# Two-layer token trunk: SSD, HGRN and gated MLPs with split-precision matmuls

A Trainium2 kernel in Tile, and a series of changes to it. Each change is traced through the code, then its result is given.

The kernel carries 512 tokens through an SSD layer, a gated MLP, an HGRN layer and a second gated MLP, with layer norms between them. The fp32 operands of the projections are split into a high and a low F32R part, and `mm3` adds three TensorE products in a PSUM bank. Several large products run as seven-product block schemes, and the weight sums of some are formed early on VectorE and parked in DRAM tensors such as `pre_h`. Generators such as `sums_early`, `block_product` and `background` interleave this side work with the main loops, so the number of `next` calls decides how much of it is issued. Tiles come from pools with a fixed number of slots per tag, and the scheduler derives the waits from the accesses.

## The inputs

The reference program's inputs, by name, type and shape:

~~~text
x: float32 [1, 512, 1024]
p: float32 [2, 1, 512, 256]
ssd_w_in: float32 [1, 1024, 5152]
ssd_conv_w: float32 [1, 4, 3072]
ssd_conv_b: float32 [1, 3072]
ssd_dt_bias: float32 [1, 32]
ssd_a_log: float32 [1, 32]
ssd_d: float32 [1, 32]
ssd_norm_w: float32 [1, 2048]
ssd_w_out: float32 [1, 2048, 1024]
hgrn_w_in: float32 [1, 1024, 4096]
hgrn_lower_bounds: float32 [1, 1024]
hgrn_norm_w: float32 [1, 128]
hgrn_w_out: float32 [1, 1024, 1024]
ln_g: float32 [2, 2, 1024]
ln_b: float32 [2, 2, 1024]
mlp_w1: float32 [2, 1024, 4096]
mlp_w2: float32 [2, 4096, 1024]
ple_w_proj: float32 [2, 256, 1024]
ple_w_gate: float32 [2, 1024, 1024]
~~~

## The kernel

This version passes the check below. Parts that the changes do not touch are left out, as marked.

~~~python
from contextlib import ExitStack, nullcontext
import numpy as np
import concourse.bass as bass
from concourse import mybir
from concourse._compat import with_exitstack
F32 = mybir.dt.float32
F32R = mybir.dt.float32r
U8 = mybir.dt.uint8
AF = mybir.ActivationFunctionType
ALU = mybir.AluOpType
PSUM = bass.MemoryType.PSUM
P = 128
T = 512
NCH = 4
D = 1024
DI = 2048
NG = 4
FF = 4096
PLE = 256
ALPHA = 4.0 ** 0.25
EPS = 1e-5
LEAD = 100
RAWS = 3
FIRST = 1000
SOON = 40
TURN = 200
PERIODS = ("TTTTTTTT",) + 2 * ("TTQTQTQTQTQTQTQ",) + ("TTTQTQTQTQTQTQQ", "QQQQQQQ")
SUMS = (60, 300, 300, 300)
JOBS = "q0 s0 q1 s1 q2 q3 b0 q4 q5 q6 q7 b1 o".split()
LEADIN = 6.0
GAPS = (6.0, 12.0, 10.0, 10.0), (13.0, 9.5, 9.5, 9.5), (10.0, 10.0, 10.0, 10.0), (14.0, 5.0, 4.0, 3.5), (3.0, 2.0, 2.5, 0.0)
CONSTS = dict(ident=P, triu=P, eps=1, convw=96, convb=24, dskip=16, snw=16, dtc=2, hlb=8, hnw=1)
@with_exitstack
def trunk(ctx: ExitStack, tc, a):
    nc = tc.nc
    pool = lambda name, bufs, **kw: ctx.enter_context(tc.tile_pool(name=name, bufs=bufs, **kw))
    cpool = pool("consts", 1)
    raws = pool("raws", RAWS)
    whip = pool("whip", 6)
    wlop = pool("wlop", 6)
    b8 = pool("b8", 9)
    accp = pool("accp", 1)
    w4 = pool("w4", 2)
    sm = pool("sm", 2)
    psj = pool("psj", 4, space=PSUM)
    pst = pool("pst", 1, space=PSUM)
    psy = pool("psy", 1, space=PSUM)
    psm = pool("psm", 1, space=PSUM)
    uid, marks = [0], {}
    def nm(s):
        uid[0] += 1
        return f"{s}_{uid[0]}"
    def mk(p, shape, tag, dt=F32, **kw):
        return p.tile(list(shape), dt, tag=tag, name=nm(tag), **kw)
    def f32(t):
        return t.bitcast(F32)
    two = dict(cv=2, cm=2)
    mlp = dict(r=8, blk=2, sg=2)
    bufs = dict(ssd=dict(two, xs=4, sz=4, xdt=2, ecs=2, ss=2), mlp0=mlp, hgrn=dict(qx=2, f=2, k=4, qo=2, qt=4, xc=2, gg=2, tot=4, sc=2, scd=2, btok=2), mlp1=mlp)
    phase = []
    def begin(name):
# ... lines 62 to 64 left out
        phase.append(tc.tile_pool(name=name, bufs=1, reuse_waits="tile"))
# ... lines 66 to 70 left out
    def tmp(tag, shape, dt=F32):
        return mk(phase[0], shape, tag, dt, bufs=phase[2].get(tag, 1))
    def bank(p, tag):
        return mk(p, [P, T], tag)
    def bc(ap, axis, n):
        v = ap.unsqueeze(axis)
        shape = list(v.shape)
        shape[axis] = n
        return v.to_broadcast(shape)
    def behind(ins):
        return nullcontext() if ins is None else tc.issue_after(ins.ins)
    def unit(src, lead=LEAD):
        n = src.shape[1]
        with tc.high_priority(offset=lead):
            raw = mk(raws, [P, 1024], "raw")
            nc.sync.dma_start(raw[:, :n], src)
        return split(raw[:, :n], lead)
    def split(f, lead=LEAD):
        n = f.shape[1]
        with tc.high_priority(offset=lead):
            hi = mk(whip, [P, 1024], "whi", F32R)
            nc.scalar.copy(hi[:, :n], f)
            lo = mk(wlop, [P, 1024], "wlo", F32R)
            nc.vector.tensor_sub(lo[:, :n], f, f32(hi[:, :n]))
        return hi, lo
    def mm3(out, sh, sl, mh, ml, start, stop, **kw):
        nc.tensor.matmul(out, sh, mh, start=start, stop=False, **kw)
        nc.tensor.matmul(out, sh, ml, start=False, stop=False, **kw)
        marks["pe"] = nc.tensor.matmul(out, sl, mh, start=False, stop=stop, **kw)
    class Split:
        def __init__(self, n):
            self.hi = [mk(b8, [P, 4, T], "b8", F32R) for _ in range((n + 3) // 4)]
            self.lo = [mk(b8, [P, 4, T], "b8", F32R) for _ in range((n + 3) // 4)]
        def h(self, k, sl=slice(0, T)):
            return self.hi[k // 4][:, k % 4, sl]
        def l(self, k, sl=slice(0, T)):
            return self.lo[k // 4][:, k % 4, sl]
    def project(src, xs, ps, m=P, tok=slice(0, T), hook=None, turn=None):
        hi, lo = src
        for k in range(8):
            c = slice(k * m, (k + 1) * m)
            mm3(ps[:m, tok], hi[:, c], lo[:, c], xs.h(k, tok), xs.l(k, tok), k == 0, k == 7)
            if k == hook:
                turn()
# ... lines 115 to 154 left out
    def ln_params(i):
        g = mk(w4, [P, D], "a")
        b = mk(w4, [P, D], "b")
        nc.gpsimd.dma_start(g, a["ln"][2 * i : 2 * i + 1, :].to_broadcast([P, D]))
        nc.gpsimd.dma_start(b, a["ln"][2 * i + 1 : 2 * i + 2, :].to_broadcast([P, D]))
        return g, b
    def layer_norm(c, gb, sums, junk):
        src = acc[:, c, :]
        mv = mk(sm, [P, 2], "lnmv")
# ... lines 164 to 175 left out
        return nc.vector.scalar_tensor_tensor(src, src, rs, gb[1], ALU.mult, ALU.add)
    def transpose_split(src, dst, c):
        sl = slice(c * P, (c + 1) * P)
        pts = bank(pst, "pt"), bank(psm, "pm")
# ... lines 180 to 189 left out
        return low
    def out_part(units, n, xs, c, h, first, scale, last=False, sums=None):
        sl = slice(c * P, (c + 1) * P)
        ps = bank(psj, "pj")
# ... lines 194 to 198 left out
        with tc.high_priority(offset=SOON if last else 0):
# ... lines 200 to 206 left out
            else:
                nc.vector.tensor_add(d, ps, d)
    def out_project(w, xs, first, after=None, turned=None, sums=None, scale=None, spread=False):
        if after is not None:
            units = [unit(w[i]) for i in range(4)]
# ... lines 212 to 220 left out
        else:
            for h in range(2):
                units = [unit(w[2 * h + i]) for i in range(2)]
                for c in range(NCH):
                    out_part(units, 4, xs, c, h, first, scale)
    def norm(i, junk=lambda: tmp("sg", [P, T])):
        gb = ln_params(i)
        h_s = Split(8)
        sums = mk(sm, [P, NCH, 2], "lnsum")
        def chunk(c):
            with tc.high_priority(offset=SOON if c < 2 or i % 2 == 0 else 0):
                marks["norm", i] = layer_norm(c, gb, sums, junk)
        def turned(c):
            marks["turned", i] = transpose_split(acc[:, c, :], h_s, c)
        return h_s, chunk, turned, sums
    def norm_blocks(i):
        gb = ln_params(i)
        sums = mk(sm, [P, NCH, 2], "lnsum")
        blk = {n: mk(b8, [P, 2, 4, 256], "b8", F32R) for n in ("a11", "a12", "a22")}
        keep = mk(b8, [P, 2, 4, 256], "b8")
        more, later = [], []
        def chunk(c):
            with tc.high_priority(offset=SOON if c < 2 else 0):
                layer_norm(c, gb, sums, lambda: tmp("sg", [P, T]))
        def put(name, cs, f):
            hi, lo = blk[name][:, 0, :, cs], blk[name][:, 1, :, cs]
            nc.scalar.copy(hi, f)
            nc.vector.tensor_sub(lo, f, f32(hi))
        def turned(c):
            src = acc[:, c, :]
            cs = slice(c % 2 * P, c % 2 * P + P)
            pts = bank(pst, "pt"), bank(psm, "pm")
            for q, pt in enumerate(pts):
                for j in range(4):
                    k = 4 * q + j
                    nc.tensor.transpose(pt[:, j * P : (j + 1) * P], src[:, k * P : (k + 1) * P], ident)
            v = [pt.rearrange("p (j t) -> p j t", j=4) for pt in pts]
            a11, a12 = keep[:, 0, :, cs], keep[:, 1, :, cs]
            with tc.high_priority(offset=TURN):
                if c < 2:
                    put("a11", cs, v[0])
                    nc.scalar.copy(a11, v[0])
                    put("a12", cs, v[1])
                    nc.scalar.copy(a12, v[1])
                    return
                if not more:
                    more.append(tmp("blk", [P, 2, 4, 256]))
                    for n in ("s3", "s2", "s1", "s4"):
                        blk[n] = mk(b8, [P, 2, 4, 256], "b8", F32R)
                s1, s3 = more[0][:, 0, :, cs], more[0][:, 1, :, cs]
                nc.scalar.copy(s1, v[1])
                nc.vector.tensor_sub(s3, a11, v[0])
                put("s3", cs, s3)
                nc.vector.tensor_add(s1, v[0], s1)
                put("a22", cs, v[1])
                nc.vector.tensor_sub(a11, s1, a11)
                put("s2", cs, a11)
            def rest():
                put("s1", cs, s1)
                nc.vector.tensor_sub(a12, a12, a11)
                put("s4", cs, a12)
            later.append(rest)
        return blk, chunk, turned, sums, later
# ... lines 284 to 286 left out
        def put(name, f):
            hi, lo = blk[name][:, 0, ks, :], blk[name][:, 1, ks, :]
            nc.scalar.copy(hi, f)
            nc.vector.tensor_sub(lo, f, f32(hi))
# ... lines 291 to 301 left out
    def weight_sums(w, lead):
        t = [[None, None] for _ in range(4)]
        def load(i, u, src):
            t[i][u] = tmp("r", [P, 1024])
            nc.sync.dma_start(t[i][u], src)
# ... lines 307 to 317 left out
        return t
    def sums_ahead(w, dst):
        for u in range(2):
            for h in range(2):
# ... lines 322 to 336 left out
                for pair in ((2, 3), (1, 0)), ((0, 1), (3, 2)):
                    lows = []
                    for n, t in pair:
                        x = halves_[t // 2][:, t % 2]
                        hi = tmp("sg", [P, T], F32R)
                        nc.scalar.copy(hi, f32(x))
                        nc.scalar.dma_start(dst[n, u, 0][:, cs], f32(hi))
                        with behind(marks["acc"]):
                            nc.vector.tensor_sub(x, f32(x), f32(hi))
                        lows.append((dst[n, u, 1][:, cs], f32(x)))
                    yield
                    with behind(marks["act"]):
                        for to, x in lows:
                            nc.scalar.dma_start(to, x)
    def sums_early(w, dst):
        for u in range(2):
            for h in range(2):
                cs = slice(h * 512, (h + 1) * 512)
                t = mk(b8, [P, 4, T], "b8")
                nc.gpsimd.tensor_copy(t[:, :, 0], toks[0][:, :, 0])
                w00, w01, w10, w11 = (t[:, i] for i in range(4))
                for x, src in zip((w01, w11, w00, w10), (w[0][1], w[1][1], w[0][0], w[1][0])):
                    nc.gpsimd.dma_start(x, src[u][:, cs])
                yield
                with behind(marks["pe"]):
                    nc.vector.tensor_sub(w11, w11, w01)
                    nc.vector.tensor_sub(w01, w01, w00)
                    for n, x in ((2, w11), (0, w01)):
                        nc.gpsimd.dma_start(dst[n, u][:, cs], x)
                yield
                with behind(marks["pe"]):
                    nc.vector.tensor_add(w00, w11, w00)
                    nc.vector.tensor_sub(w10, w10, w00)
                    for n, x in ((1, w00), (3, w10)):
                        nc.gpsimd.dma_start(dst[n, u][:, cs], x)
    def ready(dst, n):
        us = []
        for u in range(2):
            with tc.high_priority(offset=LEAD):
                hi = mk(whip, [P, 1024], "whi", F32R)
                nc.sync.dma_start(f32(hi), dst[n, u, 0])
                lo = mk(wlop, [P, 1024], "wlo", F32R)
                nc.sync.dma_start(f32(lo), dst[n, u, 1])
            us.append((hi, lo))
        return us
    def block_product(w, blk, lead, first, after=None, sums=None):
        with behind(marks.pop(("turned", 0), None) if first else None):
            t1, t2, t3, t4 = weight_sums(w, lead)
        seen = set() if first else {(i, j) for i in range(2) for j in range(2)}
        banks = {}
        def product(x, f, name, start, i, j):
            us = [split(v) if f in (t1, t2, t3, t4) else unit(v) for v in f]
            if start:
                banks[name] = [bank(psy, "py%d" % c) if name == "x" else bank(psj, "pj") for c in range(2)]
            t = blk[x]
            for c in range(2):
                ps = banks[name][c]
                sl = slice(c * P, (c + 1) * P)
                for k in range(4):
                    hi, lo = us[k // 2]
                    ks = slice((k % 2) * 512, (k % 2 + 1) * 512)
                    w_ = hi[:, ks], lo[:, ks]
                    mm3(ps, t[:, 0, k, sl], t[:, 1, k, sl], *w_, start and k == 0, k == 3, skip_group_check=True)
                d = acc[:, 2 - 2 * i + c, j * 512 : (j + 1) * 512]
                with tc.high_priority(offset=SOON if after else 0):
                    if after and f in (w[1][0], t1, t4, w[1][1]):
                        marks["acc"] = nc.vector.tensor_tensor_reduce(
                            d, ps, d, 1.0, 0.0, ALU.add, ALU.add, sums[:, 2 - 2 * i + c, j : j + 1]
                        )
                    elif (i, j) in seen:
                        marks["acc"] = nc.vector.tensor_add(d, ps, d)
                    else:
                        marks["acc"] = nc.vector.scalar_tensor_tensor(d, d, ALPHA, ps, ALU.mult, ALU.add)
            seen.add((i, j))
        p1 = lambda: product("a11", w[0][0], "x", True, 0, 0)
        p2 = lambda: product("a12", w[1][0], "z", True, 0, 0)
        p6 = lambda: product("s2", t2, "x", False, 1, 0)
        p7 = lambda: product("s3", t3, "y", True, 1, 1)
        p5 = lambda: product("s1", t1, "x", False, 1, 1)
        p4 = lambda: product("a22", t4, "y", False, 1, 0)
        p3 = lambda: product("s4", w[1][1], "x", False, 0, 1)
        for f in (p1, p7, p6, p4, p5, p2, p3) if after else (p1, p2, p6, p7, p5, p4, p3):
            f()
            if after and f is p5:
                after(0), after(1)
            if after and f is p3:
                after(2), after(3)
            yield
    def mlp_and_gate(layer, h_s, last, turns):
        w1, w2 = a[f"w1_{layer}"], a[f"w2_{layer}"]
        blocks = {}
        def hidden(g):
            names = ("a11", "a12", "a22", "s1", "s2", "s3", "s4")
            blocks[g] = {
                n: tmp("blk", [P, 2, 4, 256], F32R) if n in ("s3", "s4") else mk(b8, [P, 2, 4, 256], "b8", F32R)
                for n in names
            }
            for p in range(2):
                tiles = [4 * (2 * g + r) + 2 * p + i for r in range(2) for i in range(2)]
                us = []
                if g == p == 0:
                    for i, m in enumerate(tiles[:3]):
                        us.append((unit(w1[m]), bank(psj, "pj")))
                        hook = lambda: None
                        if i != 1:
                            def hook():
                                with behind(marks["pe"]):
                                    turns[i // 2]()
                        project(us[-1][0], h_s, us[-1][1], tok=slice(0, 256), hook=(7, 0, 3)[i], turn=hook)
                zs = []
                for r in range(2):
                    z = mk(w4, [P, 2, T], "ab"[r])
                    for i in range(2):
                        if len(us) > 2 * r + i:
                            u, ps = us[2 * r + i]
                            project(u, h_s, ps, tok=slice(256, 512))
                        else:
                            ps = bank(psj, "pj")
                            with behind(marks["norm", 2 * layer] if g == 0 and not (p and r) else None):
                                u = unit(w1[tiles[2 * r + i]])
                            project(u, h_s, ps)
                        marks["act"] = nc.scalar.activation(z[:, i], ps, AF.Relu)
                        if i == 1:
                            nc.scalar.activation(z, z, AF.Square)
                            zs.append(z)
                            if r == 1:
                                half_blocks(blocks[g], *zs, p)
                        yield
        wg, pre = a[f"wg_{layer}"], a[f"pre_{layer}"]
        wb = [[[wg[4 * j + 2 * i + u] for u in range(2)] for j in range(2)] for i in range(2)]
        ahead = sums_ahead(wb, pre)
        for g, period in enumerate(PERIODS):
            if g < 4:
                tiles = hidden(g)
            if g > 0:
                if g == 4:
                    blk, after, turned, sums, later = norm_blocks(2 * layer + 1)
                w = [[[w2[8 * g - 8 + 4 * i + 2 * j + u] for u in range(2)] for j in range(2)] for i in range(2)]
                products = block_product(w, blocks.pop(g - 1), SUMS[g - 1], g == 1, *((after, sums) if g == 4 else ()))
            for n, op in enumerate(period):
                next(tiles if op == "T" else products)
                if (g, n) == (4, 2):
                    p_s = (mk(w4, [P, 2, T], "a", F32R), mk(w4, [P, 2, T], "b", F32R))
                    praw = mk(raws, [P, 1024], "raw")
                    nc.gpsimd.dma_start(praw, a[f"pT_{layer}"].rearrange("p k t -> p (k t)"))
                    praw = praw.rearrange("p (k t) -> p k t", k=2)
                    nc.scalar.copy(p_s[0], praw)
                    nc.vector.tensor_sub(p_s[1], praw, f32(p_s[0]))
                if 0 < g < 4 and (op == "Q" or n == 1):
                    next(ahead, None)
                if g == 4:
                    for _ in ahead:
                        pass
        x_n = None if last else Split(8)
        late, mix = [], {}
        def put(name, cs, f):
            hi, lo = mix[name][:, 0, :, cs], mix[name][:, 1, :, cs]
            nc.scalar.copy(hi, f)
            nc.vector.tensor_sub(lo, f, f32(hi))
        def mix_part(h, c, v):
            cs = slice(c % 2 * P, c % 2 * P + P)
            if not mix:
                mix["keep"] = mk(b8, [P, 2, 4, 256], "b8")
            k0, k1 = (mix["keep"][:, i, :, cs] for i in range(2))
            if c < 2:
                if h:
                    nc.vector.tensor_sub(k0, v, k0)
                else:
                    nc.scalar.copy(k0, v)
                return
            if c == 2:
                mix["s2" if h else "s3"] = mk(b8, [P, 2, 4, 256], "b8", F32R)
            if h:
                nc.vector.tensor_add(k1, v, k1)
                nc.vector.tensor_sub(k0, k1, k0)
                put("s2", cs, k0)
                nc.gpsimd.dma_start(a["xd"][:, c], acc[:, c])
            else:
                nc.scalar.copy(k1, v)
                s3 = tmp("sg", [P, T]).rearrange("p (j t) -> p j t", j=4)
                nc.vector.tensor_sub(s3, k0, v)
                put("s3", cs, s3)
        def turn(h, c):
            sl = slice(c * P, (c + 1) * P)
            pt = bank(psm, "pm") if c % 2 else bank(pst, "pt")
# ... lines 522 to 529 left out
        pus, pps, held = {}, {}, {}
        def proj(c, h, parts=1, turn=None):
            if h not in pus:
                pus[h] = unit(a[f"wp_{layer}"][h])
# ... lines 534 to 536 left out
            for i in range(parts):
# ... lines 538 to 544 left out
                pps[c, h].append(pp)
        def product(x, f, c, ps, start, hook=()):
            cs = slice(c * P, (c + 1) * P)
            for k in range(4):
                hi, lo = f[k // 2]
                ks = slice((k % 2) * 512, (k % 2 + 1) * 512)
                mm3(ps, blk[x][:, 0, k, cs], blk[x][:, 1, k, cs], hi[:, ks], lo[:, ks], start and k == 0, k == 3, skip_group_check=True)
                for at in hook:
                    if (c, k) == at[:2]:
                        with behind(marks["pe"]):
                            turned(at[2])
        def finish(c, h, sg):
            if len(late) > 1 or (c, h) == (1, 1):
                with behind(marks["pe"]):
                    while late:
                        late.pop(0)()
            pp = pps.pop((c, h))
            n = 512 // len(pp)
            for i, part in enumerate(pp):
                cs = slice(i * n, (i + 1) * n)
                d = acc[:, c, h * 512 + i * n : h * 512 + (i + 1) * n]
                with tc.high_priority(offset=0 if last or not h else TURN):
                    nc.vector.tensor_mul(sg[:, cs], part, sg[:, cs])
                    (nc.vector if i == len(pp) - 1 else nc.gpsimd).tensor_add(d, sg[:, cs], d)
                if last:
                    nc.sync.dma_start(a["out"][c * P : (c + 1) * P, h * 512 + i * n : h * 512 + (i + 1) * n], d)
            if not last:
                late.append(lambda: turn(h, c))
# ... lines 573 to 712 left out
    def bc_group(g):
        bcm = []
        for which in range(2):
            ps = projected(10 * g + which)
            t = tmp(("bm", "cm")[which], [P, T])
            conv_silu(ps, 16 + 4 * which + g, t)
            bcm.append(t)
        return bcm
    def bc_prep(bcm, pt, pc):
        bm, cm = bcm
        for c in range(3):
            nc.tensor.transpose(pt[:, c * P : (c + 1) * P], bm[:, c * P : (c + 1) * P], ident)
        btok = tmp("btok", [P, 3, P])
        nc.scalar.copy(btok, pt[:, : 3 * P].rearrange("p (c n) -> p c n", c=3))
        for c in range(NCH):
            sl = slice(c * P, (c + 1) * P)
            nc.tensor.matmul(pc[:, sl], bm[:, sl], cm[:, sl], start=True, stop=True)
        cbm = tmp("cbm", [P, T])
        nc.vector.tensor_mul(
            cbm.rearrange("p (c l) -> p c l", c=NCH), pc.rearrange("p (c l) -> p c l", c=NCH), bc(triu, 1, NCH)
        )
        return btok, cbm, cm
    toks = []
    prep, live, decay, pair, conv = {}, {}, {}, {}, {}
    def x_part(j):
        with behind(conv[1][0] if j == 2 else None):
            ps = projected(10 * (j // 4) + 2 + 2 * (j % 4))
        xs = tmp("xs", [P, T])
        conv[j] = conv_silu(ps, j, xs)
        live[j] = [xs]
    def z_part(j):
        with behind(conv[7][0] if j in (4, 5) else None):
            ps = projected(10 * (j // 4) + 3 + 2 * (j % 4))
        sz = tmp("sz", [P, T])
        nc.scalar.activation(sz, ps, AF.Silu)
        if j in live:
            live[j].insert(1, sz)
        return sz
    def load_decay(j):
        csb = mk(w4, [P, 2, T], "a")
        nc.sync.dma_start(csb, bass.AP(tensor=csd.tensor, offset=csd.offset + 2 * j * T, ap=[[0, P], [T, 2], [1, T]]))
        decay[j] = csb
    def turn_pair(k, pts):
        dt_tok, w_tok, cs_tok = toks
        xw = tmp("xw", [P, 3, 2, 2, 64])
        pair[k] = [xw, mk(sm, [P, 2, 2, NCH], "cd")]
        for t, pt in enumerate(pts):
            xs = live[2 * k + t][0]
            for c in range(NCH):
                nc.tensor.transpose(pt[:, c * P : (c + 1) * P], xs[:, c * P : (c + 1) * P], ident)
        views = [pt.rearrange("p (c h q) -> p c h q", c=NCH, h=2) for pt in pts]
        for t, v in enumerate(views):
            j = 2 * k + t
            with tc.high_priority(offset=LEAD + SOON if k > 1 else 0):
                nc.vector.tensor_mul(xw[:, :, t], v[:, 0:3], bc(w_tok[:, 0:3, 2 * j : 2 * j + 2], 3, 64))
        for t, v in enumerate(views):
            j = 2 * k + t
            xdt = tmp("xdt", [P, NCH, 2, 64])
            nc.vector.tensor_mul(xdt, v, bc(dt_tok[:, :, 2 * j : 2 * j + 2], 3, 64))
            live[j].append(xdt)
    def decays(j):
        dt_tok, w_tok, cs_tok = toks
        if j % 2 == 0:
            cd = pair[j // 2][1]
            for t in range(2):
                last = decay[j + t].rearrange("p h (c l) -> p h c l", c=NCH)[:, :, :, P - 1]
                nc.scalar.activation(cd[:, t], last, AF.Exp)
        csb = decay.pop(j)
        btok, cbm, cm = prep[j // 4]
        m = mk(w4, [P, 2, T], "b")
        for r in range(2):
            for c in range(NCH):
                sl = slice(c * P, (c + 1) * P)
                nc.scalar.activation(
                    m[:, r, sl], csb[:, r, sl], AF.Relu, scale=-1.0, bias=cs_tok[:, c, 2 * j + r : 2 * j + r + 1]
                )
        ecs = tmp("ecs", [P, 2, 3 * P])
        nc.scalar.activation(ecs, csb[:, :, P:], AF.Exp)
        nc.scalar.activation(m, m, AF.Exp, scale=-1.0)
        nc.vector.tensor_mul(m, m, bc(cbm, 1, 2))
        nc.vector.tensor_mul(ecs, ecs, bc(cm[:, P:], 1, 2))
        live[j] += [m, ecs]
    def states(k):
        xw, cd = pair[k]
        btok = prep[k // 2][0]
        ps = bank(pst, "pt"), bank(psm, "pm")
        st = [ps[c // 2][:, c % 2 * 256 : c % 2 * 256 + 256] for c in range(3)]
        for c in range(3):
            nc.tensor.matmul(st[c], btok[:, c, :], xw[:, c].rearrange("p t h q -> p (t h q)"), start=True, stop=True)
        pv = tmp("pv", [P, 3, 2, 2, 64])
        st = [v.rearrange("p (t h q) -> p t h q", t=2, h=2) for v in st]
        with tc.high_priority(offset=LEAD + SOON):
            nc.vector.tensor_copy(pv[:, 0], st[0])
            for c in range(1, 3):
                nc.vector.tensor_mul(pv[:, c], pv[:, c - 1], bc(cd[:, :, :, c], 3, 64))
                nc.vector.tensor_add(pv[:, c], st[c], pv[:, c])
        pair[k].append(pv)
    def mixed(j):
        xs, sz, xdt, m, ecs = live.pop(j)
        pv = pair[j // 2][2][:, :, j % 2]
        yd = bank(psy, "py%d" % (j % 2))
        for c in range(NCH):
            sl = slice(c * P, (c + 1) * P)
            for r in range(2):
                nc.tensor.matmul(yd[64 * r : 64 * r + 64, sl], xdt[:, c, r, :], m[:, r, sl], start=True, stop=c == 0)
            for r in range(2 if c else 0):
                nc.tensor.matmul(
                    yd[64 * r : 64 * r + 64, sl],
                    pv[:, c - 1, r, :],
                    ecs[:, r, (c - 1) * P : c * P],
                    start=False,
                    stop=True,
                )
        return yd, xs, sz
    ys, ss = {}, {}
    def finish(j, yd, xs, sz):
        g, i = j // 4, j % 4
        if i == 0:
            ys[g] = Split(4)
        y = tmp("y", [P, T])
        nc.vector.scalar_tensor_tensor(y, xs, dskip[:, j : j + 1], yd, ALU.mult, ALU.add)
        nc.vector.tensor_mul(y, y, sz)
        w = snw[:, j : j + 1]
        nc.scalar.activation(ys[g].h(i), y, AF.Copy, scale=w)
        nc.vector.scalar_tensor_tensor(ys[g].l(i), y, w, f32(ys[g].h(i)), ALU.mult, ALU.subtract)
        sq = tmp("ss" if i == 0 else "sq", [P, T])
        nc.scalar.activation(sq, y, AF.Square)
        if i == 0:
            ss[g] = sq
        else:
            nc.vector.tensor_add(ss[g], ss[g], sq)
    def rms_group(g, pr):
        for c in range(NCH):
            nc.tensor.transpose(pr[:, c * P : (c + 1) * P], ss[g][:, c * P : (c + 1) * P], ident)
        ri = mk(sm, [P, NCH], "ri")
        with tc.high_priority(offset=LEAD + SOON):
            nc.vector.tensor_reduce(ri, pr.rearrange("p (c n) -> p c n", c=NCH), mybir.AxisListType.X, ALU.add)
            nc.scalar.activation(ri, ri, AF.Sqrt, scale=1.0 / 512, bias=eps)
            nc.vector.reciprocal(ri, ri)
        return ri
    def pieces(g, ri):
        for h in range(2):
            units = [unit(a["wso"][4 * g + 2 * h + i]) for i in range(2)]
            for c in range(NCH):
                out_part(units, 4, ys[g], c, h, False, ri)
                yield
    outs = iter(())
    bcm = {}
    def some(n):
        for _ in range(n):
            next(outs)
    whvg = a["whvg"]
    heads = [[[[whvg[8 * i + 4 * n + 2 * r + u] for u in range(2)] for n in range(2)] for r in range(2)] for i in range(2)]
    sums = (step for i in range(2) for step in sums_early(heads[i], a["pre_h"][i]))
    PIECES = {3: (0, 4), 4: (2, 2), 5: (0, 4), 6: (2, 2)}
    with tc.manual_schedule(engines={mybir.EngineType.PE}):
        bcm[0] = bc_group(0)
        for j in range(2):
            load_decay(j)
            x_part(j)
            z_part(j)
        prep[0] = bc_prep(bcm[0], bank(pst, "pt"), bank(psy, "py0"))
        toks.extend(dt_tail())
        turn_pair(0, (bank(psy, "py1"), bank(psj, "pj")))
        for k in range(1, 9):
            i, j = 2 * k, 2 * k + 1
            mine, theirs = PIECES.get(k, (0, 0))
            with behind(conv[1][1] if k == 1 else None):
                decays(i - 2)
            if k < 8:
                if k in (4, 6):
                    bcm[k // 2] = bc_group(k // 2)
                x_part(i)
            else:
                finish(13, *held[:2], z_part(13))
                z_part(14)
            states(k - 1)
            if k == 1:
                next(sums)
            decays(i - 1)
            some(mine)
            if k < 8:
                load_decay(i)
                x_part(j)
                load_decay(j)
            if k in (3, 5, 7):
                outs = pieces(k // 2 - 1, rms_group(k // 2 - 1, bank(psy, "py0")))
            some(theirs)
            next(sums)
            if k == 1:
                bcm[1] = bc_group(1)
            elif k < 7:
                z_part(i - 2)
                z_part(i - 1)
            elif k == 7:
                z_part(12)
                some(1)
            else:
                z_part(15)
                some(4)
            if k == 2:
                nc.sync.dma_start(acc, a["x"])
                for c in range(NCH):
                    nc.vector.tensor_scalar(acc[:, c, :], acc[:, c, :], ALPHA, None, ALU.mult)
            next(sums, None)
            done = [mixed(i - 2), (mixed(i - 1))] if k != 7 else [mixed(12)]
            if k == 7:
                live[13].insert(1, None)
                held = mixed(13)
            if k < 8:
                if k % 2 == 0:
                    prep[k // 2] = bc_prep(bcm[k // 2], bank(psj, "pj"), bank(psj, "pj"))
                turn_pair(k, (bank(pst, "pt"), bank(psm, "pm")))
            for t, d in enumerate(done):
                with tc.high_priority(offset=LEAD if (i + t) % 4 == 1 else 0):
                    finish(i - 2 + t, *d)
        some(3)
    h_s, *after = norm(0, lambda: tmp("cv", [P, T]))
    out_project(a["wso"][12:16], ys[3], False, *after, scale=rms_group(3, bank(psm, "pm")), spread=True)
    begin("mlp0")
    x_s, late, mix = mlp_and_gate(0, h_s, False, [lambda c=c: after[1](c) for c in (2, 3)])
    begin("hgrn")
    maskf = tmp("mf", [P, 32])
    nc.sync.dma_start(maskf, a["masks"][:, 0:32])
    masks = tmp("mu", [P, 112], U8)
    raw_masks = tmp("tot", [P, 256])
    nc.sync.dma_start(raw_masks[:, 0:112], a["masks"][:, 32:])
    nc.vector.tensor_copy(masks, raw_masks[:, 0:112])
    full = [tmp("sc", [P, NCH, P]) for _ in range(2)]
    for t in full:
        nc.gpsimd.memset(t, 0.0)
    lb0 = mk(cpool, [P, 8], "lb0")
    nc.vector.tensor_sub(lb0, hlb, hlb)
# ... lines 946 to 953 left out
    def gated(i):
# ... lines 955 to 966 left out
        block = lambda t, c: tuple(lambda k, u=u: t[:, u, k, c * P : (c + 1) * P] for u in range(2))
        def product(f, ps, from_c, start):
            for c in range(2):
                high, low = from_c(c)
                for k in range(4):
                    hi, lo = f[k // 2]
                    ks = slice((k % 2) * 512, (k % 2 + 1) * 512)
                    mm3(ps[c], high(k), low(k), hi[:, ks], lo[:, ks], start and k == 0, k == 3, skip_group_check=True)
                    yield 0.68
                done(c, ps[c])
        def each(to, c, f):
            for t, half in zip(to, (slice(0, 256), slice(256, 512))):
                f(t[:, c, :], half)
# ... lines 980 to 987 left out
        def joined(c, ps):
            each(sg, 2 + c, lambda d, half: vec.tensor_add(d, ps[:, half], d))
            each(sg, 2 + c, lambda d, half: nc.scalar.activation(d, d, AF.Silu))
# ... lines 991 to 998 left out
        def last(c, ps):
            with tc.high_priority(offset=TURN):
                each(v, c, lambda d, half: vec.tensor_add(d, ps[:, half], d))
        done = last
        yield from product(raw(1, 0), two(), lambda c: part(1, c), True)
        for t in range(2):
            made["v", 2 * i + t], made["g", 2 * i + t] = v[t], sg[t]
    def blocks_late():
        more = mk(accp, [P, 2, 2, 4, 256], "acc", F32R)
        for i, name in ((1, "s1"), (0, "s4")):
            mix[name] = more[:, i]
            f = mix["keep"][:, i]
            nc.scalar.copy(more[:, i, 0], f)
            vec.tensor_sub(more[:, i, 1], f, f32(more[:, i, 0]))
    def qf(h):
        ps = []
        for w in range(2):
            hi, lo = unit(a["whq"][2 * h + w])
            ps.append(bank(psj, "pj"))
            for k in range(8):
                c = slice(k * P, (k + 1) * P)
                mm3(ps[w], hi[:, c], lo[:, c], x_s.h(k), x_s.l(k), k == 0, k == 7)
                yield 0.68
            if w == 0:
                q = tmp("qx", [P, 32, 40])
                nc.scalar.copy(
                    q[:, :, 0:16].rearrange("p n (r j) -> p n r j", r=4), ps[0].rearrange("p (n j r) -> p n r j", n=32, r=4)
                )
        f = tmp("f", [P, T])
        nc.scalar.activation(f, ps[1], AF.Sigmoid)
        nc.scalar.activation(f, f, AF.Identity, scale=lbc[:, h : h + 1], bias=lb[:, h : h + 1])
        kk = tmp("k", [P, T])
        nc.scalar.activation(kk, ps[1], AF.Sigmoid, scale=-1.0)
        nc.scalar.activation(kk, kk, AF.Copy, scale=lbc[:, h : h + 1])
        made["q", h] = q, f, kk
    def out0():
        for h in range(2):
            units = [unit(a["who"][2 * h + i]) for i in range(2)]
            for c in range(NCH):
                sl = slice(c * P, (c + 1) * P)
                ps = bank(psj, "pj")
                for k in range(4):
                    hi, lo = units[k // 2]
                    ks = slice((k % 2) * 512, (k % 2 + 1) * 512)
                    mm3(ps, halves[0].h(k, sl), halves[0].l(k, sl), hi[:, ks], lo[:, ks], k == 0, k == 3)
                    yield 0.68
                d = acc[:, c, h * 512 : (h + 1) * 512]
                nc.vector.scalar_tensor_tensor(d, d, ALPHA, ps, ALU.mult, ALU.add)
    def restore():
        nonlocal acc
        acc = mk(accp, [P, NCH, D], "acc")
        for c in range(NCH):
            nc.gpsimd.dma_start(acc[:, c], a["xd"][:, c])
    def background():
        first = gated(0)
        for _ in range(8):
            yield next(first)
        for f in late:
            f()
        for job in JOBS:
            i = int(job[1:] or 0)
            if job == "o":
                yield from out0()
            elif job[0] == "s":
                nc.gpsimd.dma_start(a["xd"][:, i], acc[:, i])
                if i:
                    blocks_late()
            elif job[0] == "q":
                yield from qf(i)
            else:
                yield from gated(i) if i else first
    made = {}
    bg = background()
    credit = [0.0]
    def need(*key):
        while key not in made:
            next(bg)
        return made[key]
    def fill(n):
        credit[0] += n
        while credit[0] > 0:
            n = next(bg, None)
            if n is None:
                return
            credit[0] -= n
    vec = nc.vector
    R = range(2)
    def scores(n):
        q, f, kk = zip(*(need("q", 2 * n + r) for r in R))
        own = lambda: [bank(psy, "py%d" % r) for r in R]
        groups = lambda t: t.rearrange("p (n j r) -> p n r j", n=32, r=4)
        rj = lambda t, r: t.rearrange("p n (r j) -> p n r j", r=r)
# ... lines 1091 to 1096 left out
        yield
        def blocks(ps, base, n, moving):
            for r in R:
                for c in range(NCH):
                    for b in range(4):
# ... lines 1102 to 1108 left out
                        )
        def choose(view, at, psv):
            n = view.shape[3]
            m = masks[:, at : at + 8 * n].rearrange("p (g a b) -> p g a b", g=2, a=n)
            vec.copy_predicated(view, bc(m, 1, NCH), psv)
# ... lines 1114 to 1328 left out
def _tiles_m(w):
    k, m = w.shape
    return np.ascontiguousarray(w.reshape(k // P, P, m // P, P).transpose(2, 1, 0, 3)).reshape(m // P, P, k)
def _tiles_g(w):
    k = w.shape[0]
    v = w.reshape(k // 512, 2, 2, P, 2, 512).transpose(0, 4, 1, 3, 2, 5)
    return np.ascontiguousarray(v).reshape(k // 128, P, D)
def _tiles_h(w):
    k = w.shape[0]
    v = w.reshape(k // 256, 2, P, 2, 512).transpose(3, 0, 2, 1, 4)
    return np.ascontiguousarray(v).reshape(k // 128, P, D)
def _cols(v):
    return np.ascontiguousarray(v.reshape(-1, P).T)
def _rows(v):
    return np.ascontiguousarray(v.reshape(-1, P, v.shape[1]).transpose(1, 0, 2))
def kernel(**inputs):
# ... lines 1345 to 1363 left out
    dtc = np.tile(np.stack([g["ssd_dt_bias"][0], g["ssd_a_log"][0]], axis=1), (4, 1))
# ... lines 1365 to 1377 left out
    arrays = {
# ... lines 1379 to 1382 left out
        "wso": _tiles_g(g["ssd_w_out"][0]),
        "whq": np.stack([t[h] for h in range(8) for t in (tq, tf)]),
        "whvg": np.concatenate([_tiles_h(t)[4 * i : 4 * i + 4] for i in range(2) for t in (hv, hg)]),
        "who": _tiles_g(g["hgrn_w_out"][0]),
# ... lines 1387 to 1390 left out
    for i in range(2):
        arrays[f"w1_{i}"] = _tiles_m(g["mlp_w1"][i])
        arrays[f"w2_{i}"] = _tiles_g(g["mlp_w2"][i])
        arrays[f"wp_{i}"] = _tiles_h(g["ple_w_proj"][i])
        arrays[f"wg_{i}"] = _tiles_h(g["ple_w_gate"][i])
        arrays[f"pT_{i}"] = _rows(g["p"][i, 0].T)
    nc = _bacc.Bacc("TRN2", target_bir_lowering=False, num_devices=1, dynamic_dma_scratch_size=1024)
    feeds, args = {}, {}
    for name, v in arrays.items():
        v = np.ascontiguousarray(v)
        feeds[f"in_{name}"] = v
        args[name] = nc.dram_tensor(f"in_{name}", v.shape, mybir.dt.from_np(v.dtype), kind="ExternalInput").ap()
    for i in range(2):
        args[f"pre_{i}"] = nc.dram_tensor(f"pre_{i}", (4, 2, 2, P, D), F32).ap()
    args["pre_h"] = nc.dram_tensor("pre_h", (2, 4, 2, P, D), F32).ap()
    args["xd"] = nc.dram_tensor("xd", (P, NCH, D), F32).ap()
    args["csd"] = nc.dram_tensor("csd", (32, T), F32).ap()
    args["out"] = nc.dram_tensor("out_0", (T, D), F32, kind="ExternalOutput").ap()
    with _tile.TileContext(nc) as tc:
        trunk(tc, args)
    r = _run(nc, [feeds], core_ids=[0])
    return r.results[0]["out_0"].reshape(1, T, D)
~~~

## The check

Each version is built for the chip and then run in the instruction-level simulator with its race detector on. The run must end, and the outputs must be finite and agree with the reference within bounds. A version can fail by a data race (a PSUM bank conflict among them), a semaphore race, a deadlock, NaN or inf, wrong values, a read of memory that it has not written, or a refusal by the build. The simulator fills memory that was never written with NaN and refuses most reads of bytes that still belong to an earlier tile. Tile gives a tile its slot at its first write; tiles of one tag take their slots in the order in which the code first writes them, while other ready work may be reordered; a deadlock over slots is found when the kernel is built.

## Change 1, to the kernel above

~~~diff
--- before.py
+++ after.py
@@ -27,6 +27,7 @@
 PERIODS = ("TTTTTTTT",) + 2 * ("TTQTQTQTQTQTQTQ",) + ("TTTQTQTQTQTQTQQ", "QQQQQQQ")
 SUMS = (60, 300, 300, 300)
 JOBS = "q0 s0 q1 s1 q2 q3 b0 q4 q5 q6 q7 b1 o".split()
+SUM_STEPS = (3, 1)
 LEADIN = 6.0
 GAPS = (6.0, 12.0, 10.0, 10.0), (13.0, 9.5, 9.5, 9.5), (10.0, 10.0, 10.0, 10.0), (14.0, 5.0, 4.0, 3.5), (3.0, 2.0, 2.5, 0.0)
 CONSTS = dict(ident=P, triu=P, eps=1, convw=96, convb=24, dskip=16, snw=16, dtc=2, hlb=8, hnw=1)
@@ -750,7 +751,7 @@
         return sz
     def load_decay(j):
         csb = mk(w4, [P, 2, T], "a")
-        nc.sync.dma_start(csb, bass.AP(tensor=csd.tensor, offset=csd.offset + 2 * j * T, ap=[[0, P], [T, 2], [1, T]]))
+        (nc.sync if j < 2 else nc.gpsimd).dma_start(csb, bass.AP(tensor=csd.tensor, offset=csd.offset + 2 * j * T, ap=[[0, P], [T, 2], [1, T]]))
         decay[j] = csb
     def turn_pair(k, pts):
         dt_tok, w_tok, cs_tok = toks
@@ -898,7 +899,8 @@
             if k in (3, 5, 7):
                 outs = pieces(k // 2 - 1, rms_group(k // 2 - 1, bank(psy, "py0")))
             some(theirs)
-            next(sums)
+            if (k, 1) >= SUM_STEPS:
+                next(sums, None)
             if k == 1:
                 bcm[1] = bc_group(1)
             elif k < 7:
@@ -914,7 +916,8 @@
                 nc.sync.dma_start(acc, a["x"])
                 for c in range(NCH):
                     nc.vector.tensor_scalar(acc[:, c, :], acc[:, c, :], ALPHA, None, ALU.mult)
-            next(sums, None)
+            if (k, 2) >= SUM_STEPS:
+                next(sums, None)
             done = [mixed(i - 2), (mixed(i - 1))] if k != 7 else [mixed(12)]
             if k == 7:
                 live[13].insert(1, None)
~~~

The change moves `load_decay` from `j = 2` on to the `nc.gpsimd` queue and lets two of the three `next` calls on `sums` run only from `k = 3` on. Two things are to be checked: whether the calls that remain run both `sums_early` generators through their last stores into `pre_h`, and whether the `gpsimd` loads get their `w4` slots without a circular wait.

`sums_early` makes four passes over `u` and `h`. Each pass has two `yield`s, and its second pair of stores is issued on the resume after the second one. `sums` chains two such generators, so it yields 16 times and needs 17 calls. The line `if k == 1: next(sums)` gives one call. `(k, 1) >= SUM_STEPS` and `(k, 2) >= SUM_STEPS` hold for `k` from 3 to 8, six calls each. The sum is 13. Call 9 ends the first generator and enters the second; calls 9, 11 and 13 load its passes (0, 0), (0, 1) and (1, 0), and nothing resumes it again. No store with `u = 1` into `a["pre_h"][1]` is issued, for any `n` or either column half.

The `csb` tiles use two slots of tag "a". Their readers, `decays(i - 2)` and `decays(i - 1)`, stand ahead of `load_decay(i)` and `load_decay(j)`, so these loads close no circle.

`args["pre_h"]` has no `kind`, so no host data fills it. The `u = 1` planes of `a["pre_h"][1]` are never written, and the loads for the HGRN products find NaN there.

Verdict: it produces NaN or inf.

Result: the version produced NaN or inf.

~~~text
NonfiniteError: pre_h has 131072 nan elements, 100%
~~~

## Change 2, to the kernel above

~~~diff
--- before.py
+++ after.py
@@ -27,6 +27,7 @@
 PERIODS = ("TTTTTTTT",) + 2 * ("TTQTQTQTQTQTQTQ",) + ("TTTQTQTQTQTQTQQ", "QQQQQQQ")
 SUMS = (60, 300, 300, 300)
 JOBS = "q0 s0 q1 s1 q2 q3 b0 q4 q5 q6 q7 b1 o".split()
+SUM_STEPS = (3, 1)
 LEADIN = 6.0
 GAPS = (6.0, 12.0, 10.0, 10.0), (13.0, 9.5, 9.5, 9.5), (10.0, 10.0, 10.0, 10.0), (14.0, 5.0, 4.0, 3.5), (3.0, 2.0, 2.5, 0.0)
 CONSTS = dict(ident=P, triu=P, eps=1, convw=96, convb=24, dskip=16, snw=16, dtc=2, hlb=8, hnw=1)
@@ -750,7 +751,7 @@
         return sz
     def load_decay(j):
         csb = mk(w4, [P, 2, T], "a")
-        nc.sync.dma_start(csb, bass.AP(tensor=csd.tensor, offset=csd.offset + 2 * j * T, ap=[[0, P], [T, 2], [1, T]]))
+        (nc.sync if j < 2 else nc.gpsimd).dma_start(csb, bass.AP(tensor=csd.tensor, offset=csd.offset + 2 * j * T, ap=[[0, P], [T, 2], [1, T]]))
         decay[j] = csb
     def turn_pair(k, pts):
         dt_tok, w_tok, cs_tok = toks
@@ -914,7 +915,8 @@
                 nc.sync.dma_start(acc, a["x"])
                 for c in range(NCH):
                     nc.vector.tensor_scalar(acc[:, c, :], acc[:, c, :], ALPHA, None, ALU.mult)
-            next(sums, None)
+            if (k, 2) >= SUM_STEPS:
+                next(sums, None)
             done = [mixed(i - 2), (mixed(i - 1))] if k != 7 else [mixed(12)]
             if k == 7:
                 live[13].insert(1, None)
~~~

The change issues `load_decay` from `nc.gpsimd` for `j >= 2` and skips the `next(sums, None)` before `mixed` while `k` is below 3. Two things are to be checked: whether each `csb` load on the `gpsimd` queue follows the write of `csd` and can get its `w4` slot, and whether the remaining `next` calls carry `sums` through its last store into `pre_h`.

All loads for `j >= 2` are traced after those for `j` 0 and 1, on the same `csd`. The Trainium skill's page on DMA says that a queue does not order a DMA behind an earlier one whose data it reads; a completion wait does. That wait follows the access to `csd`, so changing the queue drops no order. Tag "a" of `w4` has two slots, and both `decays` calls of a period read the old `csb` tiles before the two new loads are issued. This place holds.

`sums` chains two generators of four passes with two `yield`s each: 16 yields, so 17 calls are needed. The calls left are one at `k == 1`, eight from the plain `next(sums)`, and six from `(k, 2) >= SUM_STEPS` for `k` 3 to 8. That is 15. Call 15 issues the last stores of pass `u = 1, h = 0` of the second generator, loads pass `u = 1, h = 1` and stops at its first `yield`.

Columns 512 to 1023 of every `a["pre_h"][1][n, 1]` are therefore never written. The tensor has no `kind`, so the loads for the HGRN products find NaN in these halves.

Verdict: it produces NaN or inf.

Result: the version produced NaN or inf.

~~~text
NonfiniteError: pre_h has 65536 nan elements, 50%
~~~

## Change 3, to the kernel above

~~~diff
--- before.py
+++ after.py
@@ -27,6 +27,7 @@
 PERIODS = ("TTTTTTTT",) + 2 * ("TTQTQTQTQTQTQTQ",) + ("TTTQTQTQTQTQTQQ", "QQQQQQQ")
 SUMS = (60, 300, 300, 300)
 JOBS = "q0 s0 q1 s1 q2 q3 b0 q4 q5 q6 q7 b1 o".split()
+SUM_STEPS = (3, 1)
 LEADIN = 6.0
 GAPS = (6.0, 12.0, 10.0, 10.0), (13.0, 9.5, 9.5, 9.5), (10.0, 10.0, 10.0, 10.0), (14.0, 5.0, 4.0, 3.5), (3.0, 2.0, 2.5, 0.0)
 CONSTS = dict(ident=P, triu=P, eps=1, convw=96, convb=24, dskip=16, snw=16, dtc=2, hlb=8, hnw=1)
@@ -750,7 +751,7 @@
         return sz
     def load_decay(j):
         csb = mk(w4, [P, 2, T], "a")
-        nc.sync.dma_start(csb, bass.AP(tensor=csd.tensor, offset=csd.offset + 2 * j * T, ap=[[0, P], [T, 2], [1, T]]))
+        (nc.sync if j < 2 else nc.gpsimd).dma_start(csb, bass.AP(tensor=csd.tensor, offset=csd.offset + 2 * j * T, ap=[[0, P], [T, 2], [1, T]]))
         decay[j] = csb
     def turn_pair(k, pts):
         dt_tok, w_tok, cs_tok = toks
@@ -887,8 +888,8 @@
                 finish(13, *held[:2], z_part(13))
                 z_part(14)
             states(k - 1)
-            if k == 1:
-                next(sums)
+            if (k, 0) >= SUM_STEPS:
+                next(sums, None)
             decays(i - 1)
             some(mine)
             if k < 8:
@@ -898,7 +899,8 @@
             if k in (3, 5, 7):
                 outs = pieces(k // 2 - 1, rms_group(k // 2 - 1, bank(psy, "py0")))
             some(theirs)
-            next(sums)
+            if (k, 1) >= SUM_STEPS:
+                next(sums, None)
             if k == 1:
                 bcm[1] = bc_group(1)
             elif k < 7:
@@ -914,7 +916,8 @@
                 nc.sync.dma_start(acc, a["x"])
                 for c in range(NCH):
                     nc.vector.tensor_scalar(acc[:, c, :], acc[:, c, :], ALPHA, None, ALU.mult)
-            next(sums, None)
+            if (k, 2) >= SUM_STEPS:
+                next(sums, None)
             done = [mixed(i - 2), (mixed(i - 1))] if k != 7 else [mixed(12)]
             if k == 7:
                 live[13].insert(1, None)
~~~

The change sends later `load_decay` transfers through `nc.gpsimd` and replaces the stepping of `sums` by up to three calls per period, none before `k = 3`. Two things are to be checked: whether these calls exhaust `sums` so that all of `pre_h` is stored, and whether the `b8` tiles of `sums_early`, first written later than before, find slots beside those of `ys` without a cycle.

`sums` yields 16 times, two per pass over eight passes, and the 17th resume issues the last two stores. `(k, 0) >= (3, 1)` is false at `k = 3`, because 0 is below 1, so it holds for `k` 4 to 8: five calls. `(k, 1)` and `(k, 2)` hold for `k` 3 to 8: six each. The total is 17, the last at `k = 8`, and every call has the default `None`, so the end of the generator raises nothing. All of `pre_h` is stored.

`b8` has nine slots. The eight-chunk operand of `project` takes four, each `ys[g] = Split(4)` takes two, and `sums_early` has one live tile, since a pass issues its last stores before the next pass writes its tile. Up to `ys[1]` that is 4 + 2 + 1 + 2 = 9. `ys[2]` is first written at the end of `k = 5`; `pieces` for group 0 made its eight steps as 4 + 2 + 2 in `k` 3 and 4. `ys[3]` comes at the end of `k = 7`, after group 1's 4 + 2 + 2 in `k` 5 and 6. Each slot is thus freed by work earlier in the code, so no cycle forms.

Verdict: it passes the check.

Result: the version passed the check.

## Change 4, to the kernel above

~~~diff
--- before.py
+++ after.py
@@ -435,14 +435,14 @@
                 tiles = [4 * (2 * g + r) + 2 * p + i for r in range(2) for i in range(2)]
                 us = []
                 if g == p == 0:
-                    for i, m in enumerate(tiles[:3]):
+                    for i, m in enumerate(tiles[: 3 if turns else 4]):
                         us.append((unit(w1[m]), bank(psj, "pj")))
                         hook = lambda: None
-                        if i != 1:
+                        if turns and i != 1:
                             def hook():
                                 with behind(marks["pe"]):
                                     turns[i // 2]()
-                        project(us[-1][0], h_s, us[-1][1], tok=slice(0, 256), hook=(7, 0, 3)[i], turn=hook)
+                        project(us[-1][0], h_s, us[-1][1], tok=slice(0, 256), hook=(7, 0, 3, 0)[i], turn=hook)
                 zs = []
                 for r in range(2):
                     z = mk(w4, [P, 2, T], "ab"[r])
@@ -452,7 +452,7 @@
                             project(u, h_s, ps, tok=slice(256, 512))
                         else:
                             ps = bank(psj, "pj")
-                            with behind(marks["norm", 2 * layer] if g == 0 and not (p and r) else None):
+                            with behind(marks["norm", 0] if (layer, g) == (0, 0) and not (p and r) else None):
                                 u = unit(w1[tiles[2 * r + i]])
                             project(u, h_s, ps)
                         marks["act"] = nc.scalar.activation(z[:, i], ps, AF.Relu)
@@ -471,17 +471,16 @@
             if g > 0:
                 if g == 4:
                     blk, after, turned, sums, later = norm_blocks(2 * layer + 1)
+                    p_s = (mk(w4, [P, 2, T], "a", F32R), mk(w4, [P, 2, T], "b", F32R))
+                    praw = mk(raws, [P, 1024], "raw")
+                    nc.sync.dma_start(praw, a[f"pT_{layer}"].rearrange("p k t -> p (k t)"))
+                    praw = praw.rearrange("p (k t) -> p k t", k=2)
+                    nc.scalar.copy(p_s[0], praw)
+                    nc.vector.tensor_sub(p_s[1], praw, f32(p_s[0]))
                 w = [[[w2[8 * g - 8 + 4 * i + 2 * j + u] for u in range(2)] for j in range(2)] for i in range(2)]
                 products = block_product(w, blocks.pop(g - 1), SUMS[g - 1], g == 1, *((after, sums) if g == 4 else ()))
             for n, op in enumerate(period):
                 next(tiles if op == "T" else products)
-                if (g, n) == (4, 2):
-                    p_s = (mk(w4, [P, 2, T], "a", F32R), mk(w4, [P, 2, T], "b", F32R))
-                    praw = mk(raws, [P, 1024], "raw")
-                    nc.gpsimd.dma_start(praw, a[f"pT_{layer}"].rearrange("p k t -> p (k t)"))
-                    praw = praw.rearrange("p (k t) -> p k t", k=2)
-                    nc.scalar.copy(p_s[0], praw)
-                    nc.vector.tensor_sub(p_s[1], praw, f32(p_s[0]))
                 if 0 < g < 4 and (op == "Q" or n == 1):
                     next(ahead, None)
                 if g == 4:
~~~

The change lets `hidden` run with empty `turns`, limits the ordering behind `marks["norm", 2 * layer]` to layer 0, and loads `praw` through `nc.sync` and forms `p_s` before the last period's products. Two things are to be checked: whether `p_s` and `praw` get their `w4` and `raws` slots at that earlier point without a cycle, and whether layer 1's `w1` units need no `behind` for correct slots and data.

Each tag of `w4` has two slots. `norm_blocks` calls `ln_params`, which takes one "a" and one "b"; `p_s` takes one more of each, two of two. The other users in the printed part of `mlp_and_gate` are the `z` tiles of `hidden`. Period 3 holds eight `T`, and the eighth runs the last `half_blocks`, so every reader of `z` stands before `p_s` in the code. `raws` has three slots, and each `unit` splits its raw tile at once. `praw` is read by the `nc.scalar.copy` and `nc.vector.tensor_sub` just below its load. Every slot wait points to earlier code, so there is no cycle.

`marks["norm", i]` is a VectorE instruction, and `behind` adds only an order edge for instructions on that engine. The data order of a `w1` unit is load, high copy, low subtraction, then `project`, and it follows from the accesses to `raw`, `hi` and `lo`. `hidden` holds at most four units at once, against six slots each in `whip` and `wlop`. With empty `turns`, four units use the four `psj` banks, and each bank gets its second 256 columns before its activation reads it.

Verdict: it passes the check.

Result: the version passed the check.

## Change 5, to the kernel above

This one passes the check and is taken as given; a later change starts from it.

~~~diff
--- before.py
+++ after.py
@@ -369,6 +369,24 @@
                     nc.vector.tensor_sub(w10, w10, w00)
                     for n, x in ((1, w00), (3, w10)):
                         nc.gpsimd.dma_start(dst[n, u][:, cs], x)
+    def sums_head(w, dst):
+        t = mk(b8, [P, 4, T], "b8")
+        nc.gpsimd.tensor_copy(t[:, :, 0], toks[0][:, :, 0])
+        b11, b12, b21, b22 = (t[:, i] for i in range(4))
+        for x, src in zip((b12, b22, b11, b21), (w[1][:, :T], w[1][:, T:], w[0][:, :T], w[0][:, T:])):
+            nc.gpsimd.dma_start(x, src)
+        yield
+        with behind(marks["pe"]):
+            nc.vector.tensor_sub(b22, b22, b12)
+            nc.vector.tensor_sub(b12, b12, b11)
+            for to, x in ((dst[0][:, :T], b22), (dst[1][:, T:], b12)):
+                nc.gpsimd.dma_start(to, x)
+        yield
+        with behind(marks["pe"]):
+            nc.vector.tensor_add(b11, b22, b11)
+            nc.vector.tensor_sub(b21, b21, b11)
+            for to, x in ((dst[0][:, T:], b11), (dst[1][:, :T], b21)):
+                nc.gpsimd.dma_start(to, x)
     def ready(dst, n):
         us = []
         for u in range(2):
~~~

## Change 6, on top of change 5

This one passes the check and is taken as given; later changes start from it.

~~~diff
--- before.py
+++ after.py
@@ -27,8 +27,10 @@
 PERIODS = ("TTTTTTTT",) + 2 * ("TTQTQTQTQTQTQTQ",) + ("TTTQTQTQTQTQTQQ", "QQQQQQQ")
 SUMS = (60, 300, 300, 300)
 JOBS = "q0 s0 q1 s1 q2 q3 b0 q4 q5 q6 q7 b1 o".split()
+BLOCKED = (4, 5, 6, 7)
+STEPS = 7
 LEADIN = 6.0
-GAPS = (6.0, 12.0, 10.0, 10.0), (13.0, 9.5, 9.5, 9.5), (10.0, 10.0, 10.0, 10.0), (14.0, 5.0, 4.0, 3.5), (3.0, 2.0, 2.5, 0.0)
+GAPS = (6.0, 12.0, 10.0, 10.0), (13.0, 9.5, 9.5, 9.5), (10.0, 10.0, 10.0, 10.0), (10.7, 5.0, 4.0, 3.5), (3.0, 2.0, 2.5, 0.0)
 CONSTS = dict(ident=P, triu=P, eps=1, convw=96, convb=24, dskip=16, snw=16, dtc=2, hlb=8, hnw=1)
 @with_exitstack
 def trunk(ctx: ExitStack, tc, a):
@@ -881,7 +883,9 @@
             next(outs)
     whvg = a["whvg"]
     heads = [[[[whvg[8 * i + 4 * n + 2 * r + u] for u in range(2)] for n in range(2)] for r in range(2)] for i in range(2)]
-    sums = (step for i in range(2) for step in sums_early(heads[i], a["pre_h"][i]))
+    wholes = [sums_early(heads[i], a["pre_h"][i]) for i in range(2)]
+    wholes[1:1] = [sums_head([a["whq"][2 * h + w] for w in range(2)], a["pre_q"][h]) for h in BLOCKED]
+    sums = (step for whole in wholes for step in whole)
     PIECES = {3: (0, 4), 4: (2, 2), 5: (0, 4), 6: (2, 2)}
     with tc.manual_schedule(engines={mybir.EngineType.PE}):
         bcm[0] = bc_group(0)
@@ -933,6 +937,10 @@
                 for c in range(NCH):
                     nc.vector.tensor_scalar(acc[:, c, :], acc[:, c, :], ALPHA, None, ALU.mult)
             next(sums, None)
+            if k > 1 or len(BLOCKED) > 4:
+                next(sums, None)
+            if k > STEPS:
+                next(sums, None)
             done = [mixed(i - 2), (mixed(i - 1))] if k != 7 else [mixed(12)]
             if k == 7:
                 live[13].insert(1, None)
@@ -1049,6 +1057,52 @@
         nc.scalar.activation(kk, ps[1], AF.Sigmoid, scale=-1.0)
         nc.scalar.activation(kk, kk, AF.Copy, scale=lbc[:, h : h + 1])
         made["q", h] = q, f, kk
+    def qf_blocks(h):
+        if "pre" not in mix:
+            mix["pre"] = mk(b8, [P, 2, D], "b8")
+        px, py = bank(psj, "pj"), bank(psj, "pj")
+        x, y, z = px[:, 0:256], py[:, 0:256], py[:, 256:512]
+        part = lambda r, n: tuple(
+            lambda k, f=f: f(4 * r + k, slice(256 * n, 256 * n + 256)) for f in (x_s.h, x_s.l)
+        )
+        block = lambda t: tuple(lambda k, u=u: t[:, u, k, :] for u in range(2))
+        def product(w, at, moving, ps, start):
+            hi, lo = w
+            for k in range(4):
+                c = slice((4 * at + k) * P, (4 * at + k + 1) * P)
+                mm3(ps, hi[:, c], lo[:, c], moving[0](k), moving[1](k), start and k == 0, k == 3, skip_group_check=True)
+                yield 0.36
+        qs = mix["pre"][:, h % 2, 0:512]
+        q1, q2, fz = (mix["pre"][:, h % 2, 256 * n : 256 * n + 256] for n in range(3))
+        raw = unit(a["whq"][2 * h])
+        yield from product(raw, 0, part(0, 0), x, True)
+        nc.scalar.copy(q1, x)
+        t32 = unit(a["pre_q"][h][0])
+        yield from product(t32, 0, block(mix["s3"]), y, True)
+        nc.scalar.copy(fz, y)
+        yield from product(t32, 1, block(mix["s2"]), x, False)
+        nc.scalar.copy(q2, x)
+        t41 = unit(a["pre_q"][h][1])
+        yield from product(t41, 0, part(1, 1), y, False)
+        vec.tensor_add(q2, y, q2)
+        yield from product(t41, 1, block(mix["s1"]), x, False)
+        vec.tensor_add(fz, x, fz)
+        yield from product(raw, 1, part(1, 0), z, True)
+        vec.tensor_add(q1, z, q1)
+        yield from product(unit(a["whq"][2 * h + 1][:, T:]), 0, block(mix["s4"]), x, False)
+        q = tmp("qx", [P, 32, 40])
+        nc.scalar.copy(
+            q[:, :, 0:16].rearrange("p n (r j) -> p n r j", r=4), qs.rearrange("p (n j r) -> p n r j", n=32, r=4)
+        )
+        f = tmp("f", [P, T])
+        nc.scalar.activation(f[:, 0:256], x, AF.Sigmoid)
+        nc.scalar.activation(f[:, 256:512], fz, AF.Sigmoid)
+        nc.scalar.activation(f, f, AF.Identity, scale=lbc[:, h : h + 1], bias=lb[:, h : h + 1])
+        kk = tmp("k", [P, T])
+        nc.scalar.activation(kk[:, 0:256], x, AF.Sigmoid, scale=-1.0)
+        nc.scalar.activation(kk[:, 256:512], fz, AF.Sigmoid, scale=-1.0)
+        nc.scalar.activation(kk, kk, AF.Copy, scale=lbc[:, h : h + 1])
+        made["q", h] = q, f, kk
     def out0():
         for h in range(2):
             units = [unit(a["who"][2 * h + i]) for i in range(2)]
@@ -1082,7 +1136,7 @@
                 if i:
                     blocks_late()
             elif job[0] == "q":
-                yield from qf(i)
+                yield from (qf_blocks if i in BLOCKED else qf)(i)
             else:
                 yield from gated(i) if i else first
     made = {}
@@ -1421,6 +1475,7 @@
     for i in range(2):
         args[f"pre_{i}"] = nc.dram_tensor(f"pre_{i}", (4, 2, 2, P, D), F32).ap()
     args["pre_h"] = nc.dram_tensor("pre_h", (2, 4, 2, P, D), F32).ap()
+    args["pre_q"] = nc.dram_tensor("pre_q", (8, 2, P, D), F32).ap()
     args["xd"] = nc.dram_tensor("xd", (P, NCH, D), F32).ap()
     args["csd"] = nc.dram_tensor("csd", (32, T), F32).ap()
     args["out"] = nc.dram_tensor("out_0", (T, D), F32, kind="ExternalOutput").ap()
~~~

## Change 7, on top of change 6

~~~diff
--- before.py
+++ after.py
@@ -28,7 +28,7 @@
 SUMS = (60, 300, 300, 300)
 JOBS = "q0 s0 q1 s1 q2 q3 b0 q4 q5 q6 q7 b1 o".split()
 BLOCKED = (4, 5, 6, 7)
-STEPS = 7
+SUM_STEPS = (2, 1)
 LEADIN = 6.0
 GAPS = (6.0, 12.0, 10.0, 10.0), (13.0, 9.5, 9.5, 9.5), (10.0, 10.0, 10.0, 10.0), (10.7, 5.0, 4.0, 3.5), (3.0, 2.0, 2.5, 0.0)
 CONSTS = dict(ident=P, triu=P, eps=1, convw=96, convb=24, dskip=16, snw=16, dtc=2, hlb=8, hnw=1)
@@ -365,8 +365,6 @@
                     nc.vector.tensor_sub(w01, w01, w00)
                     for n, x in ((2, w11), (0, w01)):
                         nc.gpsimd.dma_start(dst[n, u][:, cs], x)
-                yield
-                with behind(marks["pe"]):
                     nc.vector.tensor_add(w00, w11, w00)
                     nc.vector.tensor_sub(w10, w10, w00)
                     for n, x in ((1, w00), (3, w10)):
@@ -383,8 +381,6 @@
             nc.vector.tensor_sub(b12, b12, b11)
             for to, x in ((dst[0][:, :T], b22), (dst[1][:, T:], b12)):
                 nc.gpsimd.dma_start(to, x)
-        yield
-        with behind(marks["pe"]):
             nc.vector.tensor_add(b11, b22, b11)
             nc.vector.tensor_sub(b21, b21, b11)
             for to, x in ((dst[0][:, T:], b11), (dst[1][:, :T], b21)):
@@ -909,8 +905,6 @@
                 finish(13, *held[:2], z_part(13))
                 z_part(14)
             states(k - 1)
-            if k == 1:
-                next(sums)
             decays(i - 1)
             some(mine)
             if k < 8:
@@ -920,7 +914,8 @@
             if k in (3, 5, 7):
                 outs = pieces(k // 2 - 1, rms_group(k // 2 - 1, bank(psy, "py0")))
             some(theirs)
-            next(sums)
+            if (k, 0) >= SUM_STEPS:
+                next(sums, None)
             if k == 1:
                 bcm[1] = bc_group(1)
             elif k < 7:
@@ -937,10 +932,6 @@
                 for c in range(NCH):
                     nc.vector.tensor_scalar(acc[:, c, :], acc[:, c, :], ALPHA, None, ALU.mult)
             next(sums, None)
-            if k > 1 or len(BLOCKED) > 4:
-                next(sums, None)
-            if k > STEPS:
-                next(sums, None)
             done = [mixed(i - 2), (mixed(i - 1))] if k != 7 else [mixed(12)]
             if k == 7:
                 live[13].insert(1, None)
~~~

The change merges the two arithmetic steps of `sums_early` and of `sums_head` into one and advances `sums` once per period, twice from `k = 3` on. Two things are to be checked: whether these calls reach the last stores into `pre_h` and `pre_q`, and whether the merged subtractions and additions keep each value intact until its store from the `b8` tile has read it.

After the merge a pass of `sums_early` has one `yield` and `sums_head` has one. `wholes` then yields 4 + 4 × 1 + 4 = 12 times, and the 13th resume issues the last stores. `(k, 0) >= (2, 1)` is false at `k = 2`, so it holds for `k` 3 to 8: six calls. The unconditional `next(sums, None)` runs in eight periods. That makes 14 calls; the 13th, at `k = 8`, stores the last pass into `pre_h`, and the 14th returns `None`. The `pre_q` stores of heads 4 to 7 fall between the two `sums_early` generators and are issued earlier.

In a pass `w11` takes `w11 - w01` while `w01` is still as loaded, and `w01` takes `w01 - w00` while `w00` is still as loaded. Both are stored. Then `w00` takes `w11 + w00`, `w10` takes `w10 - w00`, and these are stored. Each quarter is overwritten once after its load, before its own store, and afterwards only read. `b22`, `b12`, `b11` and `b21` follow the same four lines. No later arithmetic can reach bytes that a store still reads, and the slot returns only after all accesses to the tile.

Verdict: it passes the check.

Result: the version passed the check.

## Change 8, on top of change 6

~~~diff
--- before.py
+++ after.py
@@ -28,7 +28,7 @@
 SUMS = (60, 300, 300, 300)
 JOBS = "q0 s0 q1 s1 q2 q3 b0 q4 q5 q6 q7 b1 o".split()
 BLOCKED = (4, 5, 6, 7)
-STEPS = 7
+SUM_STEPS = (2, 1)
 LEADIN = 6.0
 GAPS = (6.0, 12.0, 10.0, 10.0), (13.0, 9.5, 9.5, 9.5), (10.0, 10.0, 10.0, 10.0), (10.7, 5.0, 4.0, 3.5), (3.0, 2.0, 2.5, 0.0)
 CONSTS = dict(ident=P, triu=P, eps=1, convw=96, convb=24, dskip=16, snw=16, dtc=2, hlb=8, hnw=1)
@@ -365,8 +365,6 @@
                     nc.vector.tensor_sub(w01, w01, w00)
                     for n, x in ((2, w11), (0, w01)):
                         nc.gpsimd.dma_start(dst[n, u][:, cs], x)
-                yield
-                with behind(marks["pe"]):
                     nc.vector.tensor_add(w00, w11, w00)
                     nc.vector.tensor_sub(w10, w10, w00)
                     for n, x in ((1, w00), (3, w10)):
@@ -383,8 +381,6 @@
             nc.vector.tensor_sub(b12, b12, b11)
             for to, x in ((dst[0][:, :T], b22), (dst[1][:, T:], b12)):
                 nc.gpsimd.dma_start(to, x)
-        yield
-        with behind(marks["pe"]):
             nc.vector.tensor_add(b11, b22, b11)
             nc.vector.tensor_sub(b21, b21, b11)
             for to, x in ((dst[0][:, T:], b11), (dst[1][:, :T], b21)):
@@ -909,8 +905,6 @@
                 finish(13, *held[:2], z_part(13))
                 z_part(14)
             states(k - 1)
-            if k == 1:
-                next(sums)
             decays(i - 1)
             some(mine)
             if k < 8:
@@ -920,7 +914,8 @@
             if k in (3, 5, 7):
                 outs = pieces(k // 2 - 1, rms_group(k // 2 - 1, bank(psy, "py0")))
             some(theirs)
-            next(sums)
+            if (k, 0) >= SUM_STEPS:
+                next(sums, None)
             if k == 1:
                 bcm[1] = bc_group(1)
             elif k < 7:
@@ -936,10 +931,7 @@
                 nc.sync.dma_start(acc, a["x"])
                 for c in range(NCH):
                     nc.vector.tensor_scalar(acc[:, c, :], acc[:, c, :], ALPHA, None, ALU.mult)
-            next(sums, None)
-            if k > 1 or len(BLOCKED) > 4:
-                next(sums, None)
-            if k > STEPS:
+            if (k, 1) >= SUM_STEPS:
                 next(sums, None)
             done = [mixed(i - 2), (mixed(i - 1))] if k != 7 else [mixed(12)]
             if k == 7:
~~~

The change joins the two arithmetic steps of `sums_early` and `sums_head` and advances `sums` once at `k = 2` and twice per period afterwards. Two things are to be checked: whether the `b8` tiles of `sums`, taken from `k = 2` on, get slots beside `ys` without a cycle, and whether the calls suffice to issue the last stores into `pre_h`.

`b8` has nine slots. The eight-chunk operand of `project` holds four, each `ys[g] = Split(4)` holds two, and `sums` has one live tile, because each resume issues the four stores of the old tile before it writes the next. `ys[0]` comes at the end of `k = 1`, the first tile of `sums` at `k = 2`, and `ys[1]` at the end of `k = 3`: 4 + 2 + 1 + 2 = 9. `ys[2]` comes at the end of `k = 5`, after `pieces` of group 0 made its eight steps as 4 + 2 + 2 in `k` 3 and 4. `ys[3]` comes at the end of `k = 7`, after group 1's eight steps in `k` 5 and 6. Each slot is freed by earlier code, so no cycle closes.

A pass of `sums_early` now has one `yield`, as has `sums_head`, so `wholes` yields 4 + 4 + 4 = 12 times and needs 13 calls. `(k, 0) >= (2, 1)` holds for `k` 3 to 8, six calls, and `(k, 1) >= (2, 1)` for `k` 2 to 8, seven. The 13th call, at `k = 8`, issues the stores of pass `u = 1, h = 1`, and `pre_h` is complete.

Verdict: it passes the check.

Result: the version passed the check.
